# A change to a kernel

A Trainium2 kernel in raw Bass. Each change is traced through the code before it is run; then its result is given, and at the end why.

## The inputs

From the reference program:

~~~python
D_MODEL = 1024
BATCH = 1
SEQ = 128
DEPTH = 2
DEC_BATCH = 1
DEC_SEQ = 256
PAST_LEN = 128
GRID_W = 64
CHUNK = 128
Q_BLOCK = 128
SGU_GROUPS = 4
SGU_WIDTH = 256
MLA_HEADS = 4
MLA_Q_LORA = 256
MLA_KV_LORA = 128
MLA_NOPE = 64
MLA_ROPE = 32
MLA_V = 64
NA_HEADS = 4
NA_HEAD_DIM = 64
NA_WIN_ROWS = 8
NA_WIN_COLS = 16
DIFF_HEADS = 4
DIFF_QK_DIM = 64
DIFF_V_DIM = 2 * DIFF_QK_DIM
N_BRANCHES = 4
PEER_HEADS = 8
PEER_N_KEYS = 128
PEER_N_EXPERTS = PEER_N_KEYS * PEER_N_KEYS
PEER_KEY_DIM = 256
PEER_TOPK = 16
PEER_TOKEN_BLOCK = 128
ROPE_THETA = 10000.0
LN_EPS = 1e-6
NEG_BIG = -1e30
DEEPNORM_ALPHA = (2 * DEPTH) ** 0.25
DEEPNORM_BETA = (8 * DEPTH) ** -0.25
SPLITS = (SGU_WIDTH, SGU_WIDTH,
          MLA_Q_LORA, MLA_KV_LORA, MLA_ROPE,
          NA_HEADS * NA_HEAD_DIM, NA_HEADS * NA_HEAD_DIM, NA_HEADS * NA_HEAD_DIM,
          DIFF_HEADS * 2 * DIFF_QK_DIM, DIFF_HEADS * 2 * DIFF_QK_DIM, DIFF_HEADS * DIFF_V_DIM)
IN_WIDTH = sum(SPLITS)
~~~

The reference program's inputs, by name, type and shape:

~~~text
x_prompt: float32 [1, 128, 1024]
x_sample: float32 [1, 256, 1024]
cache_mla_ckv: float32 [1, 2, 128, 128]
cache_mla_krope: float32 [1, 2, 128, 32]
cache_na_k: float32 [1, 2, 128, 4, 64]
cache_na_v: float32 [1, 2, 128, 4, 64]
cache_diff_k: float32 [1, 2, 128, 4, 128]
cache_diff_v: float32 [1, 2, 128, 4, 128]
c: float32 [1, 1024]
c_ctx: float32 [1024]
w_mod: float32 [2, 1024, 6144]
b_mod: float32 [2, 6144]
w_in: float32 [2, 1024, 3232]
sgu_norm_g: float32 [2, 256]
sgu_w: float32 [2, 4, 128, 128]
sgu_b: float32 [2, 4, 128]
mla_q_norm_g: float32 [2, 256]
mla_w_uq: float32 [2, 256, 384]
mla_kv_norm_g: float32 [2, 128]
mla_w_ukv: float32 [2, 128, 512]
na_rpb: float32 [2, 4, 15, 31]
diff_lambda_q1: float32 [2, 64]
diff_lambda_k1: float32 [2, 64]
diff_lambda_q2: float32 [2, 64]
diff_lambda_k2: float32 [2, 64]
diff_norm_g: float32 [2, 128]
w_branch_a: float32 [2, 256, 1024]
w_branch_b: float32 [2, 256, 1024]
w_branch_c: float32 [2, 256, 1024]
w_branch_d: float32 [2, 512, 1024]
w_gate: float32 [2, 1024, 4096]
b_gate: float32 [2, 4096]
w_out: float32 [2, 1024, 1024]
ln1_g: float32 [2, 1024]
ln1_b: float32 [2, 1024]
peer_w_q: float32 [2, 1024, 2048]
peer_subkeys: float32 [2, 8, 2, 128, 128]
peer_u: float32 [2, 16384, 1024]
peer_v: float32 [2, 16384, 1024]
ln2_g: float32 [2, 1024]
ln2_b: float32 [2, 1024]
~~~

## The kernel

This version passes the check below. Parts that the changes do not touch are left out, as marked.

~~~python
from contextlib import ExitStack
import math
import numpy as np
import concourse.bass as bass
from concourse import mybir
F32 = mybir.dt.float32
I32 = mybir.dt.int32
U32 = mybir.dt.uint32
ALU = mybir.AluOpType
ACT = mybir.ActivationFunctionType
AX = mybir.AxisListType
P = 128
D = 1024
KD = D // P
DEPTH = 2
NT = 3
NTOK = NT * P
GRID_W = 64
EPS = 1e-6
ALPHA = (2 * DEPTH) ** 0.25
HEADS = 4
NOPE, ROPE, MV = 64, 32, 64
MQK = NOPE + ROPE
NA_D = 64
DQK, DV = 64, 128
PH, TOPK, NKEYS = 8, 16, 128
NEXP = NKEYS * NKEYS
KSEL = PH * TOPK
GROUP = 4
STEPS = KSEL // (2 * GROUP)
NEG_BIG = -1e30
LOWEST = -3.0e38
IN_W = 3232
AU, AV, CQ, CKV, KR, NQ, NK, NV, DQ, DK, DVO = 0, 256, 512, 768, 896, 928, 1184, 1440, 1696, 2208, 2720
C_CKV, C_KR, C_NK, C_NV, C_DK, C_DV, C_W = 0, 128, 160, 416, 672, 1184, 1696
OUT_A, OUT_B, OUT_C, OUT_D, OUT_W = 0, 256, 512, 768, 1280
R_SG, R_KVG, R_DG, R_LAM, R_L1G, R_L1B, R_L2G, R_L2B, R_W = 0, 256, 384, 512, 768, 1792, 2816, 3840, 4864
C_BM, C_BG, C_SB, C_QG, C_LI, C_LO, COLS = 0, 48, 80, 84, 86, 88, 89
K_ID, K_ON, K_MA, K_IO, K_C16, K_S16, K_C32, K_S32, K_EPS, K_W = 0, 128, 256, 512, 528, 560, 592, 656, 720, 721
W_SLOT = 4 * 512
W_RING = 4
TT_FIRST = [0, 3, 7, 11]
B_NQ, B_NK, B_DQ, B_DK, TT_BLOCKS = 3, 5, 7, 11, 15
TT_SRC = [[CQ, CQ + 128, CKV], [NQ, NQ + 128, NK, NK + 128],
          [DQ + 128 * i for i in range(4)], [DK + 128 * i for i in range(4)]]
TT_CACHE = {0: [(2, C_CKV)], 1: [(2, C_NK), (3, C_NK + 128)], 3: [(i, C_DK + 128 * i) for i in range(4)]}
HEAD_LIST = [(t, kind, h) for kind in "BCD" for t in range(NT) for h in range(HEADS)]
BRANCH_K = [2, 2, 2, 4]
ROWS = [(w, m) for w, (t, kind, h) in enumerate(HEAD_LIST) for m in range(2 if kind == "D" else 1)]
ROW_OF = {wm: r for r, wm in enumerate(ROWS)}
P_BUFS = 6
HEAD_LAG = 2
def key_blocks(t):
    return [0] if t == 0 else [1, 2, 3]
def spread(ap, axis, n):
    shape = list(ap.shape)
    shape[axis] = n
    return ap.broadcast_to(shape)
def head_step(w):
    scores = [("s", w, m) for m in range(2 if HEAD_LIST[w][1] == "D" else 1)] if w < len(HEAD_LIST) else []
    pt = [("pt", w - HEAD_LAG)] if 0 <= w - HEAD_LAG < len(HEAD_LIST) else []
    o = [("o", w - HEAD_LAG - 1)] if w > HEAD_LAG else []
    return scores, pt + o
GATES_FIRST = [("gate", 0, n) for n in range(4)]
def branch_items(b):
    ot = [("ot", b, k) for k in range(BRANCH_K[b])]
    out = []
    for half in range(2):
        gates = [("gate", b, 4 * half + n) for n in range(4)]
        products = [("br", b, 4 * half + n) for n in range(4)]
        if half == 0:
            out += {0: ot, 3: gates + ot}.get(b, ot + gates) + products
        else:
            out += gates + products
    if b == 3:
        out[len(out) // 2:len(out) // 2] = [("gb", i, q) for i in (0, 1) for q in range(2)]
    return out
def middle_order():
    per = len(HEAD_LIST) // 3
    for w in range(len(HEAD_LIST) + HEAD_LAG + 1):
# ... lines 81 to 83 left out
        if i == 0:
# ... lines 85 to 87 left out
            share = [[] for _ in range(steps)]
            for n, x in enumerate(late):
                share[wait + n * (steps - wait) // len(late)].append(x)
        yield from scores
        yield from share[i]
        yield from rest
MOD_FIRST = [("mod", 0)] + [x for j in range(1, 4) for x in (("mod", j), ("modt", j - 1))] + [("modt", 3)]
PROJ_ORDER = []
for _j in range(7):
    PROJ_ORDER += [("proj", _j, t) for t in range(NT)]
    if _j < 6:
        PROJ_ORDER += [("macc", 4 + _j, 0), ("macc", 4 + _j, 1), ("modt", 4 + _j)]
MOD_LAST = [("mod", 10), ("mod", 11), ("modt", 10), ("modt", 11)]
def plan_items():
    out = [(x, "v") for x in MOD_FIRST]
    out += [(("hT", t, q), "av"[q]) for t in range(NT) for q in range(2)]
    out += [(x, "v" if x[0] == "modt" else "a") for x in PROJ_ORDER if x[0] != "macc"]
    out += [(x, "a") for x in GATES_FIRST]
    out += [(("sgu", t), "v") for t in range(NT)]
    out += [(("tt", t, g), "v" if g == 0 else "a") for t in range(4) for g in range(4) if t < NT or g in TT_CACHE]
    out += [(("mq", t), "v") for t in range(NT)]
    out += [(("kv", b), "a") for b in range(4)]
    out += [(("mqt", t), "v") for t in range(NT)]
    out += [(("mkt", b), "a") for b in range(4)]
    for it in list(middle_order()) + branch_items(3):
        if it[0] == "s":
            t, kind, h = HEAD_LIST[it[1]]
            out.append((it, "v" if kind == "C" and t else "p"))
        else:
            out.append((it, "v" if it[0] in ("o", "br", "mod", "modt") else "a"))
    out += [(("mix", j, t), "v") for j in range(2) for t in range(NT)]
    out += [(x, "a") for x in MOD_LAST]
    out += [(("h2T", t, q), "av"[q]) for t in range(NT) for q in range(2)]
    out += [(("h2", t, q), "av"[q]) for t in range(NT) for q in range(2)]
    out += [(("gb", i, q), "a") for i in (2, 3) for q in range(2)]
    out += [(("pq", c), "av"[c % 2]) for c in range(16)]
    out += [(("ps", t, q), "av"[q % 2]) for t in range(NT) for q in range(4)]
    return out
ITEMS = plan_items()
INDEX = {name: n for n, (name, _) in enumerate(ITEMS)}
EVAC_BY = [who for _, who in ITEMS]
EVAC_COUNT = [sum(w == who for w in EVAC_BY[:n + 1]) for n, who in enumerate(EVAC_BY)]
TOPK_PIECES = 15
BEST_PIECE = 11
STEP_PIECES = [[(1 + n // TOPK_PIECES, n % TOPK_PIECES) for n in range(2 * TOPK_PIECES)
                if n * STEPS // (2 * TOPK_PIECES) == i] for i in range(STEPS)]
SLOTS = []
# ... lines 135 to 150 left out
SLOT_OF = {s: n for n, s in enumerate(SLOTS)}
def last_item(s):
    return {"mod": lambda: ("modt" if 4 <= s[1] < 10 else "mod", s[1]), "in": lambda: ("proj", s[1], NT - 1), "small": lambda: ("kv", 3),
            "gate": lambda: ("gate", s[1], 4 * s[2] + 3), "branch": lambda: ("br", s[1], 4 * s[2] + 3),
            "out": lambda: ("mix", s[1], NT - 1), "pq": lambda: ("pq", 4 * s[1] + 3), "sub": lambda: ("ps", NT - 1, 3)}[s[0]]()
S_UQ, S_UKV, S_SW, S_W = 0, 768, 1280, 1792
def build(nc, a, outs):
    with ExitStack() as ctx:
        def sb(name, words, dt=F32):
            return ctx.enter_context(nc.sbuf_tensor(name, [P, words], dt))
        def sem(name):
            s = ctx.enter_context(nc.semaphore(name))
            return s
        x = sb("x", NT * D)[:, :].rearrange("p (t d) -> p t d", t=NT)
        hT = sb("hT", KD * NTOK)[:, :].rearrange("p (k n) -> p k n", k=KD)
        rows = sb("rows", R_L1G)
        bias = sb("bias", 2 * HEADS * 256)[:, :].rearrange("p (t h n) -> p t h n", t=2, h=HEADS)
        cols = sb("cols", COLS)
        consts = sb("consts", K_W)
        modacc = sb("modacc", 1024)[:, :].rearrange("p (c n) -> p c n", c=2)
        modrow = diag = modacc[:, 0, :]
        modrow2 = modacc[:, 1, :]
        modT = sb("modT", 96)[:, :].rearrange("p (n c) -> p n c", c=2)
        silu = sb("silu", 16)[:, :].rearrange("p (k c) -> p k c", c=2)
        wring = sb("wring", W_RING * W_SLOT)
        stat = sb("stat", 256)
        psum = ctx.enter_context(nc.psum_tensor("psum", [P, 8, 512], F32))
        ident = consts[:, K_ID:K_ID + P]
        ones = consts[:, K_ON:K_ON + P]
        WORK = 31744
        work = sb("work", WORK)
        def region(at, words):
            assert at + words <= WORK
            return work[:, at:at + words]
        proj = region(0, NT * IN_W).rearrange("p (t n) -> p t n", t=NT)
        TTO = NT * IN_W
        TT = region(TTO, TT_BLOCKS * 512).rearrange("p (b n) -> p b n", b=TT_BLOCKS)
# ... lines 188 to 190 left out
        VB = region(o, 4 * 256).rearrange("p (b n) -> p b n", b=4)
        o += 4 * 256
        MQT = region(o, HEADS * NTOK).rearrange("p (h n) -> p h n", h=HEADS)
        o += HEADS * NTOK
        MKT = region(o, HEADS * 512).rearrange("p (h n) -> p h n", h=HEADS)
# ... lines 196 to 198 left out
        MQ = region(o, NT * 384).rearrange("p (t n) -> p t n", t=NT)
        KB = region(o + NT * 384, 4 * 384).rearrange("p (b h n) -> p b h n", b=4, h=HEADS)
        PB = region(o, P_BUFS * 384).rearrange("p (r n) -> p r n", r=P_BUFS)
        o += (NT + 4) * 384
        PT = region(o, 2 * 384).rearrange("p (r b n) -> p r b n", r=2, b=3)
        o += 2 * 384
        xn = region(o, NT * D).rearrange("p (t d) -> p t d", t=NT)
# ... lines 206 to 212 left out
        S = [region(at, 2048).rearrange("p (c n) -> p c n", c=16) for at in (0, WORK - 4096, WORK - 2048)]
# ... lines 214 to 221 left out
        xn2 = region(0, NT * D).rearrange("p (t d) -> p t d", t=NT)
# ... lines 223 to 228 left out
        lnrows = region(o, 2 * D)
# ... lines 230 to 244 left out
        sems = {n: sem(n) for n in names}
# ... lines 246 to 251 left out
        loaded, psum_full, dve_evac, act_evac = (sems[n] for n in names[:4])
        def bank(name):
            return psum[:, INDEX[name] % 8, :]
        def full(eng, name):
            eng.wait_ge(psum_full, INDEX[name] + 1)
        def evacuated(eng, name):
            n = INDEX[name]
            if EVAC_BY[n] == "p":
                eng.wait_ge(sems["probs_ready"], ROW_OF[name[1:]] + 1)
            else:
                eng.wait_ge(dve_evac if EVAC_BY[n] == "v" else act_evac, EVAC_COUNT[n])
        def all_evacuated(eng, names_):
            for who in "va":
                last = [n for n in names_ if EVAC_BY[INDEX[n]] == who]
                if last:
                    evacuated(eng, max(last, key=lambda n: INDEX[n]))
        with nc.Block() as block:
            @block.sync
            def _(sp):
                for t in range(NT):
                    src = a["x_prompt"][0] if t == 0 else a["x_sample"][0, (t - 1) * P:t * P, :]
                    sp.dma_start(x[:, t, :], src).then_inc(setup_loaded, 16)
                sp.dma_start(consts[:, :], a["consts"]).then_inc(setup_loaded, 16)
                sp.dma_start(silu, a["cond"]).then_inc(setup_loaded, 16)
                sp.wait_ge(setup_loaded, 80)
            @block.scalar
            def _(act):
                act.wait_ge(setup_loaded, 80)
                nc.scalar.activation(silu, silu, ACT.Silu).then_inc(setup_done, 1)
            @block.tensor
            def _(pe):
                pe.wait_ge(setup_done, 2)
            @block.vector
            def _(dve):
                nc.vector.memset(experts[:, NT * KSEL:], 0).then_inc(setup_done, 1)
                dve.wait_ge(setup_done, 2)
            @block.gpsimd
            def _(pool):
                pool.wait_ge(setup_done, 2)
        nc.all_engine_barrier()
        with nc.Fori(0, DEPTH) as l:
            with nc.Block() as block:
                @block.sync
                def _(sp):
                    lay = bass.ds(l, 1)
                    def cols_of(name, j, width, k0, nk):
                        w = a[name][lay].rearrange("a (k p) n -> p (a k) n", p=P)
                        return w[:, k0:k0 + nk, j:j + width]
                    for n, s in enumerate(SLOTS):
# ... lines 301 to 309 left out
                        if kind == "small":
                            sp.dma_start(wring[:, base:base + S_W],
                                         a["small"][lay].rearrange("a p n -> p (a n)")).then_inc(ready, 16)
                        elif kind == "sub":
                            sp.dma_start(wring[:, base:base + W_SLOT],
                                         a["subT"][lay].rearrange("a p n -> p (a n)")).then_inc(ready, 16)
                        elif kind == "branch":
                            dst = wring[:, base:base + W_SLOT].rearrange("p (k n) -> p k n", k=4)[:, 0:BRANCH_K[s[1]], :]
                            sp.dma_start(dst, cols_of("w_branch_" + "abcd"[s[1]], 512 * s[2], 512, 0, BRANCH_K[s[1]])).then_inc(ready, 16)
                        else:
                            name = {"mod": "w_mod", "in": "w_in", "gate": "w_gate", "out": "w_out", "pq": "peer_w_q"}[kind]
                            col = (s[1] * 2 + s[2]) * 512 if kind == "gate" else s[1] * 512
                            width = min(512, IN_W - col) if kind == "in" else 512
                            dst = wring[:, base:base + W_SLOT].rearrange("p (k n) -> p k n", k=4)[:, :, 0:width]
                            sp.dma_start(dst, cols_of(name, col, width, 4 * s[-1], 4)).then_inc(ready, 16)
                    sp.wait_ge(sems["ln1_done"], 1)
                    sp.dma_start(lnrows, a["rows"][lay, R_L2G:R_W].broadcast_to([P, 2 * D])).then_inc(loaded, 16)
                    for t in range(NT):
                        sp.wait_ge(sems["x_ready"], t + 1)
# ... lines 329 to 332 left out
                def _(pe):
                    def slot(s, k):
                        n = SLOT_OF[s]
                        pe.wait_ge(w_ready[n % W_RING], 16 * (n // W_RING + 1))
                        base = (n % W_RING) * W_SLOT
                        return wring[:, base:base + W_SLOT].rearrange("p (k n) -> p k n", k=k)
                    def room(name):
                        if INDEX[name] >= 8:
                            evacuated(pe, ITEMS[INDEX[name] - 8][0])
                        return bank(name)
                    def mod_item(it):
                        j = it[1]
                        out = room(it)
                        if it[0] == "mod":
                            w = [slot(("mod", j, k), 4) for k in range(2)]
                            for k in range(KD):
                                last = nc.tensor.matmul(out[0:2, :], silu[:, k, :], w[k // 4][:, k % 4, :],
                                                        start=(k == 0), stop=(k == KD - 1))
                        else:
                            if j < 4 or j >= 10:
                                evacuated(pe, ("mod", j))
                            else:
                                pe.wait_ge(sems["macc_ready"], j - 3)
                            for n in range(4):
                                if j < 4 or j >= 10:
                                    last = nc.tensor.transpose(out[:, 2 * n:2 * n + 2], (modrow2 if j == 11 else modrow)[0:2, n * P:(n + 1) * P], ident[0:2, 0:2])
                                else:
                                    for c in range(2):
                                        last = nc.tensor.matmul(out[:, 2 * n + c:2 * n + c + 1], modacc[:, c, n * P:(n + 1) * P],
                                                                ones[:, 0:1], start=True, stop=True)
                        last.then_inc(psum_full, 1)
                    for it in MOD_FIRST:
                        mod_item(it)
                    def spread_gains(i, q):
                        out = room(("gb", i, q))
                        pe.wait_ge(sems["diag_ready"], 2 * i + q + 1)
                        nc.tensor.matmul(out, ones, diag[:, :], start=True, stop=True).then_inc(psum_full, 1)
                    def transposed(kind, src, ready, count):
                        for t in range(NT):
                            pe.wait_ge(ready, count + t)
                            for q in range(2):
                                out = room((kind, t, q))
                                for k in range(4):
                                    last = nc.tensor.transpose(out[:, k * P:(k + 1) * P],
                                                               src[:, t, (4 * q + k) * P:(4 * q + k + 1) * P], ident)
                                last.then_inc(psum_full, 1)
                    transposed("hT", xn, sems["xn_ready"], 1)
                    all_evacuated(pe, [("hT", t, q) for t in range(NT) for q in range(2)])
                    for it in PROJ_ORDER:
                        if it[0] == "modt":
                            mod_item(it)
                        if it[0] != "proj" or it[2]:
                            continue
                        j = it[1]
                        width = min(512, IN_W - 512 * j)
                        outb = [room(("proj", j, t)) for t in range(NT)]
# ... lines 389 to 399 left out
                    def branch_item(it):
                        b, n = it[1:]
                        if it[0] == "gb":
                            spread_gains(b, n)
                            return
                        out = room(it)
                        if it[0] == "ot":
                            if b in (1, 2):
                                evacuated(pe, ("o", 12 * b - 1))
                            elif b == 3:
                                pe.wait_ge(sems["outs_ready"], 1)
                            else:
                                evacuated(pe, ("sgu", NT - 1))
                            c = [OUT_A, OUT_B, OUT_C, OUT_D][b] + n * P
                            for t in range(NT):
                                last = nc.tensor.transpose(out[:, t * P:(t + 1) * P], proj[:, t, c:c + P], ident)
                        elif it[0] == "gate":
                            w = [slot(("gate", b, n // 4, k), 4) for k in range(2)]
                            for k in range(KD):
                                last = nc.tensor.matmul(out[:, 0:NTOK], w[k // 4][:, k % 4, n % 4 * P:(n % 4 + 1) * P], hT[:, k, :],
                                                        start=(k == 0), stop=(k == KD - 1))
                        else:
                            w = slot(("branch", b, n // 4), 4)
                            all_evacuated(pe, [("ot", b, k) for k in range(BRANCH_K[b])])
                            for k in range(BRANCH_K[b]):
                                last = nc.tensor.matmul(out[:, 0:NTOK], w[:, k, n % 4 * P:(n % 4 + 1) * P], outT[b][:, k, :],
                                                        start=(k == 0), stop=(k == BRANCH_K[b] - 1))
                        last.then_inc(psum_full, 1)
# ... lines 428 to 511 left out
                                last = nc.tensor.matmul(out[:, 0:P if kind == "D" else 64], PT[:, w % 2, i, :], v,
                                                        start=(i == 0), stop=(i == len(blocks) - 1))
# ... lines 514 to 519 left out
                        for half in range(2):
                            w = slot(("out", j, half), 4)
                            for t in range(NT):
                                for k in range(4):
                                    kk = 4 * half + k
                                    last = nc.tensor.matmul(outb[t], mergedT[:, kk, t * P:(t + 1) * P], w[:, k, :],
                                                            start=(kk == 0), stop=(kk == KD - 1))
                                if half == 1:
                                    last.then_inc(psum_full, 1)
                    for it in MOD_LAST:
                        mod_item(it)
                    transposed("h2T", xn2, sems["xn_ready"], NT + 1)
                    for t in range(NT):
                        all_evacuated(pe, [("h2T", t, 0), ("h2T", t, 1)])
                        for q in range(2):
                            out = room(("h2", t, q))
                            for k in range(4):
                                last = nc.tensor.transpose(out[:, k * P:(k + 1) * P], hT[:, 4 * q + k, t * P:(t + 1) * P], ident)
                            last.then_inc(psum_full, 1)
                    for i in (2, 3):
                        for q in range(2):
# ... lines 541 to 563 left out
                def _(act):
                    cond = [0, 1, 1]
                    def taken(ins):
                        return ins.then_inc(act_evac, 1)
                    lay = bass.ds(l, 1)
                    act.dma_start(cols[:, :], a["cols"][lay].rearrange("a p n -> p (a n)")).then_inc(loaded, 16)
                    act.dma_start(rows[:, :], a["rows"][lay, 0:R_L1G].broadcast_to([P, R_L1G])).then_inc(loaded, 16)
                    act.dma_start(cache, a["cache"][lay].rearrange("a p n -> p (a n)")).then_inc(loaded, 16)
                    act.dma_start(bias.rearrange("p t h n -> p (t h n)"),
                                 a["rpb"][lay].rearrange("a p n -> p (a n)")).then_inc(loaded, 16)
                    def take_gains(i, q):
                        full(act, ("gb", i, q))
                        taken(nc.scalar.copy(gains[:, i % 2, q * 512:(q + 1) * 512], bank(("gb", i, q))))
                    def shift_scale(kind, t, q, sh, sc):
                        full(act, (kind, t, q))
                        evacuated(act, ("modt", 3 if kind == "hT" else 9))
                        for k in range(4):
                            n = 4 * q + k
                            last = nc.scalar.activation(hT[:, n, t * P:(t + 1) * P], bank((kind, t, q))[:, k * P:(k + 1) * P],
                                                        ACT.Identity, bias=modT[:, sh + n, cond[t]:cond[t] + 1],
                                                        scale=modT[:, sc + n, cond[t]:cond[t] + 1])
                        taken(last)
                    sq = [0]
                    def square_roots(width, scale):
                        sq[0] += 1
                        act.wait_ge(sems["sqin"], sq[0])
                        nc.scalar.activation(stat[:, 16:16 + width], stat[:, 0:width], ACT.Sqrt,
                                             bias=consts[:, K_EPS:K_EPS + 1], scale=scale).then_inc(sems["sqout"], 1)
                    square_roots(NT, 1.0)
                    for t in range(NT):
# ... lines 594 to 604 left out
                    def branch_item(it):
                        b, n = it[1:]
                        if it[0] == "gb":
                            take_gains(b, n)
                            return
                        full(act, it)
                        if it[0] == "ot":
                            if n == 0 and b >= 2:
                                full(act, ("o", 12 * b - 1))
                            taken(nc.scalar.copy(outT[b][:, n, :], bank(it)[:, 0:NTOK]))
                        elif it[0] == "gate":
                            i = 8 * b + n
                            if 4 <= i < 12:
                                evacuated(act, ("br", 0, i - 4))
                            elif i >= 12:
                                act.wait_ge(sems["merge_done"], i - 11)
                            else:
                                act.wait_ge(sems["bias_ready"], 1)
                            nc.scalar.activation(sg[:, n % 4, :], bank(it)[:, 0:NTOK], ACT.Exp, scale=-1.0,
                                                 bias=cols[:, C_BG + i:C_BG + i + 1]).then_inc(sems["sigmoid_exp"], 1)
                            act.wait_ge(sems["sigmoid_exp"], i + 1)
                            taken(nc.scalar.add(sg[:, n % 4, :], sg[:, n % 4, :], 1.0))
                    for it in GATES_FIRST:
                        branch_item(it)
                    act.wait_ge(sems["lam_in"], 1)
                    nc.scalar.activation(stat[:, 48:50], stat[:, 46:48], ACT.Exp).then_inc(sems["lam_out"], 1)
                    act.wait_ge(sems["new_ready"], 1)
                    for i, (c, width) in enumerate([(CKV, 128), (KR, 32), (NK, 256), (NV, 256), (DK, 512), (DVO, 512)]):
# ... lines 633 to 653 left out
                    for it in middle_order():
# ... lines 655 to 662 left out
                        if it[0] == "s":
# ... lines 664 to 672 left out
                            ins = nc.scalar.activation(PB[:, r % P_BUFS, 0:nk], src, ACT.Exp, bias=stat[:, 64 + r:65 + r],
                                                       scale=scale, accum_out=stat[:, 112 + r:113 + r])
                            ins.then_inc(sems["probs_ready"], 1)
                        elif it[0] == "pt":
                            full(act, it)
                            if w >= 2:
                                full(act, ("o", w - 2))
                            taken(nc.scalar.copy(PT[:, w % 2, 0:nk // P, :],
                                                 bank(it)[:, 0:nk].rearrange("p (b n) -> p b n", n=P)))
                    full(act, ("o", len(HEAD_LIST) - 1))
                    act.dma_start(lnrows, a["rows"][lay, R_L1G:R_L2G].broadcast_to([P, 2 * D])).then_inc(loaded, 16)
                    square_roots(NT * HEADS, 1.0 / DV)
                    for it in branch_items(3):
                        if it[0] != "br":
                            branch_item(it)
                    full(act, ("gb", 1, 1))
                    for it in MOD_LAST:
                        j = it[1]
                        full(act, it)
                        if it[0] == "mod":
                            taken(nc.scalar.copy((modrow2 if j == 11 else modrow)[0:2, :], bank(it)[0:2, :]))
                        else:
                            for n in range(4):
                                last = nc.scalar.activation(modT[:, 4 * j + n, :], bank(it)[:, 2 * n:2 * n + 2], ACT.Identity,
                                                            bias=cols[:, C_BM + 4 * j + n:C_BM + 4 * j + n + 1])
                            taken(last)
                    for t in range(NT):
                        square_roots(1, 1.0)
                        square_roots(1, 1.0)
                        if t:
                            shift_scale("h2T", t - 1, 0, 24, 32)
                    shift_scale("h2T", NT - 1, 0, 24, 32)
                    for t in range(NT):
                        full(act, ("h2", t, 0))
                        taken(nc.scalar.copy(h2[:, t, 0:512], bank(("h2", t, 0))))
                    for i in (2, 3):
                        for q in range(2):
                            take_gains(i, q)
                    for c in range(0, 16, 2):
                        full(act, ("pq", c))
                        taken(nc.scalar.copy(qT[:, c, :], bank(("pq", c))[:, 0:NTOK]))
                    for t in range(NT):
                        for q in (0, 2):
                            full(act, ("ps", t, q))
                            taken(nc.scalar.copy(S[t][:, 4 * q:4 * q + 4, :],
                                                 bank(("ps", t, q)).rearrange("p (c n) -> p c n", n=P)))
                    def softmax_exp(t):
                        act.wait_ge(sems["best_ready"], t + 1)
                        gt = gates[:, t * KSEL:(t + 1) * KSEL]
                        nc.scalar.activation(gt, gt, ACT.Exp).then_inc(sems["gate_exp"], 1)
                    def expert_gelus(t, i):
                        for g in range(2):
                            act.wait_ge(sems["dots_ready"], i * (2 * GROUP) + GROUP * (2 * STEPS * t + g + 1))
                            nc.scalar.activation(acts[:, GROUP * g:GROUP * (g + 1)], dots[:, GROUP * g:GROUP * (g + 1)],
                                                 ACT.Gelu).then_inc(sems["gelu_ready"], 1)
# ... lines 728 to 739 left out
                def _(dve):
                    cond = [0, 1, 1]
                    steps = [0]
                    dve_step = sems["dve_step"]
                    def step(ins):
                        steps[0] += 1
                        ins.then_inc(dve_step, 1)
                    def sync():
                        dve.wait_ge(dve_step, steps[0])
                    def link(ins):
                        step(ins)
                        sync()
                    def taken(ins):
                        return ins.then_inc(dve_evac, 1)
                    sq = [0]
                    def roots(width):
                        sync()
                        sq[0] += 1
                        dve.sem_inc(sems["sqin"], 1)
                        dve.wait_ge(sems["sqout"], sq[0])
                        link(nc.vector.reciprocal(stat[:, 32:32 + width], stat[:, 16:16 + width]))
                    bn = stat[:, 160:256]
                    def mean_var(slot_, src, width):
                        nb = (width + 511) // 512
                        part = bn[:, 12 * (slot_ % 3):12 * (slot_ % 3) + 6 * nb]
                        for i in range(nb):
                            step(nc.vector.bn_stats(part[:, 6 * i:6 * i + 6], src[:, i * (width // nb):(i + 1) * (width // nb)]))
                        sync()
                        link(nc.vector.bn_aggr(bn[:, 36 + 2 * slot_:38 + 2 * slot_], part))
                        step(nc.vector.tensor_copy(stat[:, slot_:slot_ + 1], bn[:, 37 + 2 * slot_:38 + 2 * slot_]))
                    def normalised(dst, ts, ready):
                        for i, t in enumerate(ts):
                            nc.vector.tensor_scalar(dst[:, t, :], x[:, t, :], bn[:, 36 + 2 * i:37 + 2 * i], stat[:, 32 + i:33 + i],
                                                    ALU.subtract, ALU.mult).then_inc(ready, 1)
                    def diagonals(pair):
                        for i in pair:
# ... lines 776 to 790 left out
                    normalised(xn, range(NT), sems["xn_ready"])
                    dve.wait_ge(loaded, 64)
                    for lo in (8, 32):
                        step(nc.vector.tensor_scalar(cols[:, C_BM + lo:C_BM + lo + 8], cols[:, C_BM + lo:C_BM + lo + 8], 1.0, None, ALU.add))
# ... lines 795 to 797 left out
                    def mod_products(j, half):
# ... lines 799 to 813 left out
                        if half == 1:
                            sync()
                            dve.sem_inc(sems["macc_ready"], 1)
                    def mod_item(it):
                        j = it[1]
                        full(dve, it)
                        if it[0] == "mod":
                            if j:
                                full(dve, ("modt", j - 1))
                            taken(nc.vector.tensor_copy(modrow[0:2, :], bank(it)[0:2, :]))
                        else:
                            taken(nc.vector.tensor_tensor(modT[:, 4 * j:4 * j + 4, :],
                                                          bank(it)[:, 0:8].rearrange("p (n c) -> p n c", c=2),
                                                          spread(cols[:, C_BM + 4 * j:C_BM + 4 * j + 4].unsqueeze(2), 2, 2), ALU.add))
                    for it in MOD_FIRST:
                        mod_item(it)
                    def shift_scale(kind, t, sh, sc):
                        full(dve, (kind, t, 1))
                        evacuated(dve, ("modt", 3 if kind == "hT" else 9))
                        for k in range(4):
                            n = 4 + k
                            last = nc.vector.tensor_scalar(hT[:, n, t * P:(t + 1) * P], bank((kind, t, 1))[:, k * P:(k + 1) * P],
                                                           modT[:, sc + n, cond[t]:cond[t] + 1],
                                                           modT[:, sh + n, cond[t]:cond[t] + 1], ALU.mult, ALU.add)
                        taken(last)
# ... lines 839 to 872 left out
                    dve.sem_inc(sems["new_ready"], 1)
                    def rotate(dst, src, t, groups, half, kc, ks):
                        cs = spread(consts[:, kc + (t - 1) * half:kc + t * half].unsqueeze(1), 1, groups)
                        sn = spread(consts[:, ks + (t - 1) * half:ks + t * half].unsqueeze(1), 1, groups)
                        x1, x2 = src[:, :, 0:half], src[:, :, half:2 * half]
                        bufs = [hold[:, i * groups * half:(i + 1) * groups * half].rearrange("p (g n) -> p g n", g=groups)
                                for i in range(4)]
                        for b_, (u, v) in zip(bufs, [(x1, cs), (x2, sn), (x2, cs), (x1, sn)]):
                            step(nc.vector.tensor_tensor(b_, u, v, ALU.mult))
                        sync()
                        step(nc.vector.tensor_tensor(dst[:, :, 0:half], bufs[0], bufs[1], ALU.subtract))
                        return nc.vector.tensor_tensor(dst[:, :, half:2 * half], bufs[2], bufs[3], ALU.add)
# ... lines 885 to 945 left out
                    def branch_item(it):
                        b, n = it[1:]
                        evacuated(dve, ("gate", b, n))
                        link(nc.vector.reciprocal(sg[:, n % 4, :], sg[:, n % 4, :]))
                        full(dve, it)
                        dst = mergedT[:, n, :] if b == 0 else sg[:, n % 4, :]
                        taken(nc.vector.tensor_tensor(dst, bank(it)[:, 0:NTOK], sg[:, n % 4, :], ALU.mult))
                        if b:
                            evacuated(dve, it)
                            nc.vector.tensor_tensor(mergedT[:, n, :], mergedT[:, n, :], sg[:, n % 4, :], ALU.add)\
                                .then_inc(sems["merge_done"], 1)
                    for it in middle_order():
# ... lines 958 to 981 left out
                        elif it[0] == "pt":
# ... lines 983 to 987 left out
                            if kind == "D":
# ... lines 989 to 991 left out
                                nc.vector.scalar_tensor_tensor(out=p1, in0=p1, scalar=stat[:, 112 + r:113 + r], in1=p2,
                                                               op0=ALU.mult, op1=ALU.add).then_inc(sems["weights_ready"], 1)
                        else:
                            r = ROW_OF[(w, 0)]
# ... lines 996 to 1024 left out
                    dve.sem_inc(sems["merged_ready"], 1)
                    def residual(t, j, src, gain):
                        xs = x[:, t, 512 * j:512 * (j + 1)]
                        tb = tmp if gain < 2 else y[:, 1, 512 * j:512 * (j + 1)]
                        first = nc.vector.tensor_tensor(tb, src, gains[:, gain % 2, 512 * j:512 * (j + 1)], ALU.mult)
                        return first, (lambda: nc.vector.scalar_tensor_tensor(out=xs, in0=xs, scalar=ALPHA, in1=tb,
                                                                              op0=ALU.mult, op1=ALU.add))
                    all_evacuated(dve, [("gb", i, q) for i in (0, 1) for q in range(2)])
                    def take_mix(j, t):
                        full(dve, ("mix", j, t))
                        first, second = residual(t, j, bank(("mix", j, t)), cond[t])
                        taken(first)
                        evacuated(dve, ("mix", j, t))
                        link(second())
                    for j in range(2):
                        for t in range(NT):
                            take_mix(j, t)
                    def affine(ts, ready):
                        for t in ts:
                            step(nc.vector.tensor_tensor(x[:, t, :], x[:, t, :], lnrows[:, 0:D], ALU.mult))
                        sync()
                        for t in ts:
                            ins = nc.vector.tensor_tensor(x[:, t, :], x[:, t, :], lnrows[:, D:2 * D], ALU.add)
                            if ready is None:
                                step(ins)
                            else:
                                ins.then_inc(ready, 1)
                    def layer_norm(ts):
                        for i, t in enumerate(ts):
                            mean_var(i, x[:, t, :], D)
                        roots(len(ts))
                        for i, t in enumerate(ts):
                            step(nc.vector.tensor_scalar(x[:, t, :], x[:, t, :], bn[:, 36 + 2 * i:37 + 2 * i], stat[:, 32 + i:33 + i],
                                                         ALU.subtract, ALU.mult))
                        sync()
                    dve.wait_ge(loaded, 80)
                    for t in range(NT):
                        layer_norm([t])
                        affine([t], None)
                        sync()
                        mean_var(0, x[:, t, :], D)
                        roots(1)
                        normalised(xn2, [t], sems["xn_ready"])
                        if t:
                            shift_scale("h2T", t - 1, 24, 32)
                    dve.sem_inc(sems["ln1_done"], 1)
                    shift_scale("h2T", NT - 1, 24, 32)
# ... lines 1072 to 1078 left out
                    for t in range(NT):
                        for q in (1, 3):
                            full(dve, ("ps", t, q))
                            taken(nc.vector.tensor_copy(S[t][:, 4 * q:4 * q + 4, :],
                                                        bank(("ps", t, q)).rearrange("p (c n) -> p c n", n=P)))
                    def top16(n, src, vals, idxs):
                        for c in range(n):
                            step(nc.vector.max(vals(c)[:, 0:8], src(c)))
# ... lines 1087 to 1165 left out
                    def expert_step(t, i):
                        for g in range(2):
                            for j in range(GROUP * g, GROUP * (g + 1)):
                                dve.wait_ge(gotU[j], l * per_layer + i * 16 + 16 * (STEPS * t + 1))
                                nc.vector.tensor_tensor_reduce(ringU[:, j, :], ringU[:, j, :], h2[:, t, :], 1.0, 0.0,
                                                               ALU.mult, ALU.add, dots[:, j:j + 1]).then_inc(sems["dots_ready"], 1)
                        for g in range(2):
                            dve.wait_ge(sems["gelu_ready"], i * 2 + (2 * STEPS * t + g + 1))
# ... lines 1174 to 1181 left out
                            for j in range(GROUP * g, GROUP * (g + 1)):
                                dve.wait_ge(acc_done, i * 10 + (10 * STEPS * t + 10 + 5 * g + 1 + j - GROUP * g))
                                nc.vector.scalar_tensor_tensor(out=y[:, 0, :], in0=ringV[:, j, :], scalar=wts[:, j:j + 1],
                                                               in1=y[:, 0, :], op0=ALU.mult, op1=ALU.add).then_inc(acc_done, 1)
                    for t in range(NT):
                        step(nc.vector.memset(y[:, 0, :], 0.0))
# ... lines 1188 to 1193 left out
                        else:
                            with dve.Fori(0, STEPS) as i:
                                expert_step(t, i)
                        dve.wait_ge(acc_done, 10 * STEPS * (t + 1) + 10)
                        all_evacuated(dve, [("gb", i, q) for i in (2, 3) for q in range(2)])
                        for j in range(2):
                            first, second = residual(t, j, y[:, 0, 512 * j:512 * (j + 1)], 2 + cond[t])
                            link(first)
                            link(second())
                        layer_norm([t])
                        dve.wait_ge(loaded, 96)
                        affine([t], sems["x_ready"])
                    dve.wait_ge(sems["x_ready"], NT)
                @block.gpsimd
                def _(pool):
                    for t in range(NT):
                        with pool.Fori(0, STEPS) as i:
                            for g in range(2):
                                for ring, table, got in ((ringU, "peer_u", gotU), (ringV, "peer_v", gotV)):
                                    if table == "peer_u":
# ... lines 1214 to 1225 left out
_OUTS = [(1, 128, 1024), (1, 256, 1024), (2, 128, 128), (2, 128, 32), (2, 128, 256), (2, 128, 256), (2, 128, 512), (2, 128, 512)]
_SHAPES = [(1, 128, 1024), (1, 256, 1024), (1, 2, 128, 128), (1, 2, 128, 32), (1, 2, 128, 4, 64), (1, 2, 128, 4, 64),
           (1, 2, 128, 4, 128), (1, 2, 128, 4, 128)]
def shape_constants():
# ... lines 1230 to 1235 left out
    c[:, K_MA:K_MA + 256] = np.tile(np.where(inside, 0.0, NEG_BIG), (2, 4))
# ... lines 1237 to 1257 left out
    cols = cat([colT(v["b_mod"], 48), colT(v["b_gate"], 32), v["sgu_b"].transpose(0, 2, 1), colT(v["mla_q_norm_g"], 2), fixed], 2)
# ... lines 1259 to 1276 left out
def kernel(**inputs):
    import concourse.bacc as _bacc
    from concourse.bass_utils import run_bass_kernel_spmd as _run
    nc = _bacc.Bacc("TRN2", target_bir_lowering=False, num_devices=1)
    arrays = {f"in_{n}": w for n, w in layouts({k: np.asarray(w) for k, w in inputs.items()}).items()}
    a = {n[3:]: nc.dram_tensor(n, w.shape, F32, kind="ExternalInput").ap() for n, w in arrays.items()}
    outs = [nc.dram_tensor(f"out_{i}", s, F32, kind="ExternalOutput").ap() for i, s in enumerate(_OUTS)]
    build(nc, a, outs)
    r = _run(nc, [arrays], core_ids=[0])
    return tuple(r.results[0][f"out_{i}"].reshape(s) for i, s in enumerate(_SHAPES))
~~~

## The check

Each version is built for the chip and then run in the instruction-level simulator with its race detector on. The run must end, and the outputs must be finite and agree with the reference within bounds. A version can fail by a data race, a semaphore race, a deadlock, NaN or inf, wrong values, a read of memory that it has not written, or a refusal by the build. The simulator fills memory that was never written with NaN and refuses most reads of bytes that still belong to an earlier tile. The race detector takes semaphore waits and drains, with what follows from them, as order. Queue order serves between TensorE's matmuls and transposes, except in the row-tile case below; on another engine it does not order a compute instruction's write after an earlier compute instruction's read, whatever the distance. It also counts as data races, when nothing orders them, two engines on one PSUM bank and 32-partition quadrant, reads included; two matmuls from different row tiles of one tiling mode into one bank and quadrant; and two Pool instructions in which different Q7 cores both read or both write the same 16 partitions, the cores being counted from each operand's start partition. A wait on an engine's compute instruction covers its earlier compute instructions. Most reads of SBUF or PSUM bytes last written under another tensor's name are refused, padding included.

## Change 1, to the kernel above

~~~diff
--- before.py
+++ after.py
@@ -97,7 +97,7 @@
     PROJ_ORDER += [("proj", _j, t) for t in range(NT)]
     if _j < 6:
         PROJ_ORDER += [("macc", 4 + _j, 0), ("macc", 4 + _j, 1), ("modt", 4 + _j)]
-MOD_LAST = [("mod", 10), ("mod", 11), ("modt", 10), ("modt", 11)]
+MOD_LAST = [[("mod", 10)], [("mod", 11), ("modt", 10)], [("modt", 11)]]
 def plan_items():
     out = [(x, "v") for x in MOD_FIRST]
     out += [(("hT", t, q), "av"[q]) for t in range(NT) for q in range(2)]
@@ -116,8 +116,8 @@
         else:
             out.append((it, "v" if it[0] in ("o", "br", "mod", "modt") else "a"))
     out += [(("mix", j, t), "v") for j in range(2) for t in range(NT)]
-    out += [(x, "a") for x in MOD_LAST]
-    out += [(("h2T", t, q), "av"[q]) for t in range(NT) for q in range(2)]
+    for t in range(NT):
+        out += [(("h2T", t, q), "av"[q]) for q in range(2)] + [(x, "a") for x in MOD_LAST[t]]
     out += [(("h2", t, q), "av"[q]) for t in range(NT) for q in range(2)]
     out += [(("gb", i, q), "a") for i in (2, 3) for q in range(2)]
     out += [(("pq", c), "av"[c % 2]) for c in range(16)]
@@ -367,8 +367,8 @@
                         out = room(("gb", i, q))
                         pe.wait_ge(sems["diag_ready"], 2 * i + q + 1)
                         nc.tensor.matmul(out, ones, diag[:, :], start=True, stop=True).then_inc(psum_full, 1)
-                    def transposed(kind, src, ready, count):
-                        for t in range(NT):
+                    def transposed(kind, src, ready, count, ts):
+                        for t in ts:
                             pe.wait_ge(ready, count + t)
                             for q in range(2):
                                 out = room((kind, t, q))
@@ -376,7 +376,7 @@
                                     last = nc.tensor.transpose(out[:, k * P:(k + 1) * P],
                                                                src[:, t, (4 * q + k) * P:(4 * q + k + 1) * P], ident)
                                 last.then_inc(psum_full, 1)
-                    transposed("hT", xn, sems["xn_ready"], 1)
+                    transposed("hT", xn, sems["xn_ready"], 1, range(NT))
                     all_evacuated(pe, [("hT", t, q) for t in range(NT) for q in range(2)])
                     for it in PROJ_ORDER:
                         if it[0] == "modt":
@@ -526,9 +526,10 @@
                                                             start=(kk == 0), stop=(kk == KD - 1))
                                 if half == 1:
                                     last.then_inc(psum_full, 1)
-                    for it in MOD_LAST:
-                        mod_item(it)
-                    transposed("h2T", xn2, sems["xn_ready"], NT + 1)
+                    for t in range(NT):
+                        transposed("h2T", xn2, sems["xn_ready"], NT + 1, [t])
+                        for it in MOD_LAST[t]:
+                            mod_item(it)
                     for t in range(NT):
                         all_evacuated(pe, [("h2T", t, 0), ("h2T", t, 1)])
                         for q in range(2):
@@ -685,23 +686,26 @@
                     for it in branch_items(3):
                         if it[0] != "br":
                             branch_item(it)
-                    full(act, ("gb", 1, 1))
-                    for it in MOD_LAST:
-                        j = it[1]
-                        full(act, it)
-                        if it[0] == "mod":
-                            taken(nc.scalar.copy((modrow2 if j == 11 else modrow)[0:2, :], bank(it)[0:2, :]))
-                        else:
-                            for n in range(4):
-                                last = nc.scalar.activation(modT[:, 4 * j + n, :], bank(it)[:, 2 * n:2 * n + 2], ACT.Identity,
-                                                            bias=cols[:, C_BM + 4 * j + n:C_BM + 4 * j + n + 1])
-                            taken(last)
+                    def last_mods(t):
+                        for it in MOD_LAST[t]:
+                            j = it[1]
+                            full(act, it)
+                            if it[0] == "mod":
+                                full(act, ("gb", 1, 1))
+                                taken(nc.scalar.copy((modrow2 if j == 11 else modrow)[0:2, :], bank(it)[0:2, :]))
+                            else:
+                                for n in range(4):
+                                    last = nc.scalar.activation(modT[:, 4 * j + n, :], bank(it)[:, 2 * n:2 * n + 2], ACT.Identity,
+                                                                bias=cols[:, C_BM + 4 * j + n:C_BM + 4 * j + n + 1])
+                                taken(last)
                     for t in range(NT):
                         square_roots(1, 1.0)
                         square_roots(1, 1.0)
                         if t:
                             shift_scale("h2T", t - 1, 0, 24, 32)
+                            last_mods(t - 1)
                     shift_scale("h2T", NT - 1, 0, 24, 32)
+                    last_mods(NT - 1)
                     for t in range(NT):
                         full(act, ("h2", t, 0))
                         taken(nc.scalar.copy(h2[:, t, 0:512], bank(("h2", t, 0))))
@@ -1040,11 +1044,9 @@
                         for t in range(NT):
                             take_mix(j, t)
                     def affine(ts, ready):
-                        for t in ts:
-                            step(nc.vector.tensor_tensor(x[:, t, :], x[:, t, :], lnrows[:, 0:D], ALU.mult))
-                        sync()
-                        for t in ts:
-                            ins = nc.vector.tensor_tensor(x[:, t, :], x[:, t, :], lnrows[:, D:2 * D], ALU.add)
+                        for i, t in enumerate(ts):
+                            ins = nc.vector.scalar_tensor_tensor(out=x[:, t, :], in0=x[:, t, :], scalar=stat[:, 32 + i:33 + i],
+                                                                 in1=lnrows[:, D:2 * D], op0=ALU.mult, op1=ALU.add)
                             if ready is None:
                                 step(ins)
                             else:
@@ -1054,8 +1056,8 @@
                             mean_var(i, x[:, t, :], D)
                         roots(len(ts))
                         for i, t in enumerate(ts):
-                            step(nc.vector.tensor_scalar(x[:, t, :], x[:, t, :], bn[:, 36 + 2 * i:37 + 2 * i], stat[:, 32 + i:33 + i],
-                                                         ALU.subtract, ALU.mult))
+                            step(nc.vector.scalar_tensor_tensor(out=x[:, t, :], in0=x[:, t, :], scalar=bn[:, 36 + 2 * i:37 + 2 * i],
+                                                                in1=lnrows[:, 0:D], op0=ALU.subtract, op1=ALU.mult))
                         sync()
                     dve.wait_ge(loaded, 80)
                     for t in range(NT):
@@ -1200,8 +1202,8 @@
                             first, second = residual(t, j, y[:, 0, 512 * j:512 * (j + 1)], 2 + cond[t])
                             link(first)
                             link(second())
+                        dve.wait_ge(loaded, 96)
                         layer_norm([t])
-                        dve.wait_ge(loaded, 96)
                         affine([t], sems["x_ready"])
                     dve.wait_ge(sems["x_ready"], NT)
                 @block.gpsimd
~~~

### Trace

**Step 1. The hunks in order.**
- `MOD_LAST` becomes three lists: [mod10], [mod11, modt10], [modt11].
- `plan_items` interleaves h2T pairs with these lists, which changes INDEX, banks (`INDEX % 8`) and EVAC_COUNT.
- `transposed` takes `ts`; hT passes `range(NT)`.
- PE runs h2T for one t, then `MOD_LAST[t]`.
- ACT gets `last_mods(t)`, called after each `shift_scale`; `full(act, ("gb", 1, 1))` moves before each mod copy.
- `affine` becomes one x*stat[32+i]+lnrows[D:2D].
- `layer_norm` ends in (x-mean)*lnrows[0:D].
- `dve.wait_ge(loaded, 96)` moves ahead of `layer_norm([t])`.

**Step 2. Do the plan and PE emit in one order?** Let mix(0,0) have index N.
- mix holds N..N+5, h2T00 N+6, h2T01 N+7, mod10 N+8.
- h2T10 N+9, h2T11 N+10, mod11 N+11, modt10 N+12.
- h2T20 N+13, h2T21 N+14, modt11 N+15, and h2(0,0) N+16.

PE loops t=0: two transposes, mod10. t=1: two, mod11, modt10. t=2: two, modt11. The sequence matches, so `wait_ge(psum_full, INDEX+1)` means the named item. The total is still ten items, so later banks do not move.

**Step 3. Evacuation counts.** The plan's "a" order is h2T00, mod10, h2T10, mod11, modt10, h2T20, modt11, h2(0,0). In ACT, t=1 does `shift_scale(...0...)` then `last_mods(0)`. t=2 does h2T10, mod11, modt10. After the loop come h2T20 and modt11. It is identical. DVE increments for h2T01, h2T11, h2T21 in order. Every `evacuated` count names the right instruction.

**Step 4. Does bank reuse stay guarded?** `room` asks for the item eight back. mod10 waits for mix(0,0), h2T10 for mix(0,1), modt10 for N+4, h2T20 for N+5. h2T21 waits for h2T00 (ACT), modt11 for h2T01 (DVE), h2(0,0) for mod10 (ACT). Other live items sit in different banks, so no two engines share a bank unordered.

**Step 5. Is there a cycle?**
- DVE t=0 raises `sqin` twice. ACT answers at once, as it no longer stops for mods. `xn_ready` reaches NT+1 = 4 and PE does h2T0 and mod10.
- DVE t=1 gets both roots, then `xn_ready` 5. ACT then takes h2T00 and mod10. PE emits h2T1 and mod11, and modt10 after `evacuated(pe, ("mod", 10))`, which ACT meets without needing modt10.
- DVE t=1 takes h2T01 and enters t=2. ACT answers its two roots only after mod10, which PE issued before h2T1, so there is no circle.
- At t=2 `xn_ready` 6 comes before DVE takes h2T11. ACT takes h2T10, mod11, modt10. PE finishes h2T2 and modt11, whose `mod` 11 wait ACT has met. ACT ends with h2T20 and modt11.

No wait points backwards.

**Step 6. Weight slots.** mod10 still precedes mod11 and both precede pq, as before. `last_item` for mod 10 and 11 names the mod item. Lines 135 to 150, which build SLOTS, are left out; nothing printed there is changed.

**Step 7. Can ACT overwrite modrow too early?** `modrow` is `diag`, read by PE for gb(1,1). The moved `full(act, ("gb", 1, 1))` stands immediately before the copy, in both mod items. It also covers the older modacc matmuls on PE, and DVE's diag write that preceded the gb read through `diag_ready`. modrow2 is a separate half, so mod11's copy cannot hit modrow while modt10 reads it. Each modt on PE waits for its own mod.

**Step 8. modT.** ACT writes columns 40..47 while ACT and DVE read 24..39 for h2T. These bytes are disjoint, and `evacuated(..., ("modt", 9))` covers the reads.

**Step 9. Who reads 40..47?** The gain diagonals for i = 2, 3 do. In the old order, DVE's `sqout` wait also came after ACT's modt11 write. Now modt11 follows ACT's last root, so that side order is gone. Does another line order it? PE's h2 items require only N+8..N+13 and the h2T evacuations, none covering N+15. A wait inside `diagonals`, or beside its call in lines 1072 to 1078, has to do it. Those lines are left out. No fault can be read from the printed code, and this remains the open risk. Overwriting diag after modt10 and modt11 read their rows depends on the same unseen place.

**Step 10. Arithmetic of the norm.** Before: ((x-m)*r)*g + b. After: (x-m)*g, then *r + b. With `ts=[t]`, i is 0: the mean is bn[36:37] and r is stat[32:33], written by the linked `reciprocal` in `roots(1)`. Only rounding differs. lnrows holds gain first, bias second, as the old `affine` used them.

**Step 11. Operands.** `scalar_tensor_tensor` takes [128,1024] in0 and in1 in SBUF from partition 0 and a [P,1] fp32 scalar, the form already used in `residual` with an immediate scalar. The Trainium skill ("VectorE: DVE Perf Modes") allows a [P,1] scalar operand and warns of quadrant mismatch and of stale same-engine reads. All operands start in quadrant 0. The reads of x after layer_norm are behind `sync()`.

**Step 12. Later life of stat[32].** Its new reader is `affine`. In LN1 `step(ins)` and `sync()` precede the next `roots`. In LN2 the reader increments only `x_ready`. The next tile's `reciprocal` writes stat[32]; is that read ordered? `mean_var` issues stepped `bn_stats` afterwards and calls `sync()`, and a wait on a compute instruction covers earlier compute instructions of its engine. That closes the write after read, as do the linked residuals before it.

**Step 13. lnrows.** LN1's first read follows `dve.wait_ge(loaded, 80)`. LN2's gain is now read inside `layer_norm`, behind the moved wait on 96. The overwriting SP load waits for `ln1_done`, raised after all LN1 affines were synced. Could waiting earlier hang? SP's load needs ln1_done and the weight slots, whose last items are pq and ps work that needs no `x_ready`.

**Step 14. hT and xn2.** ACT writes hT after `full(h2T)`, which is later on PE than all gate reads. PE's h2 reads wait on `all_evacuated` for that t. xn2 writes follow DVE's full mix, hence PE's earlier reads.

**Step 15. Weighing.** No printed line fails. The riskiest new access in view is `affine`'s late read of stat[32], closed by `sync()` in `mean_var`. The remaining doubt is a data race on modT 40..47 if the unseen diagonal code lacks a modt11 wait. The forecast is a pass.

Verdict before the run: it passes the check (chance of passing: 77 in 100).

### Result

The version passed the check.

## Why change 1 passed

A near version failed with a data race:

~~~text
RaceCondition: Single-core race (core 0)
READ(work) without proper synchronization with prior op WRITE(work) that updates loaded to 96, but this READ only waited on loaded >= 80. The prior op is SDMA packets on HWDGE queue of SP (qSPDynamicHW) engines 0,1,2,3,4,5,6,7,8,9,10,11,12,13,14,15 (#83 on engine 0).
Prior Instruction I-562 :  SP DMACopy out=[dt.float32@work_set+22400:[[31744, 128], [1, 2048]], R64[SP_bcreg0_lo:SP_bcreg0_hi]] in=[dt.float32@in_rows_set:R[SP_tmp_560][[0, 128], [1, 2048]], R64[SP_bcreg0_lo:SP_bcreg0_hi]] queue=qSPDynamicHW mode=Copy oob_is_err=True cce_op=AluOpType.bypass single_packet=False ant_dge_precooked=True  update:S[loaded]+=16
[cut]
~~~

From that version to this one:

~~~diff
--- before.py
+++ after.py
@@ -1203,6 +1203,6 @@
                             link(first)
                             link(second())
+                        dve.wait_ge(loaded, 96)
                         layer_norm([t])
-                        dve.wait_ge(loaded, 96)
                         affine([t], sems["x_ready"])
                     dve.wait_ge(sems["x_ready"], NT)
~~~

The easiest place to break is the first read of the second norm's gain. `layer_norm` now multiplies by `lnrows[:, 0:D]`, so it needs the gain row, which previously only `affine` read. For the final norm those bytes come from SP's load of `R_L2G:R_W` into `lnrows`. That load is the sixth counted on `loaded`: the four ACT loads give 64, `R_L1G:R_L2G` gives 80 and this one gives 96. The line `dve.wait_ge(loaded, 96)` now stands before `layer_norm([t])`, so the read follows the full landing.

The near version kept that wait between `layer_norm([t])` and `affine`. Its message names a READ of `work` that "only waited on loaded >= 80" and a prior SP DMACopy of 2048 words per partition that updates `loaded` to 96. The width fits `lnrows`. The reader is not named, but it is likely the new `scalar_tensor_tensor` in `layer_norm`. Only the place of the wait differs between the two.

The rule comes from the message. The Trainium skill's "DMA: Bandwidth & Descriptors" agrees: only the full completion count shows that the data landed. In the first norm, `dve.wait_ge(loaded, 80)` already precedes the read, and `ln1_done` holds SP's overwrite back.

On a chip. No chip run of this version is shown, and a pass in the simulator leaves that open.

The trace in hindsight. The forecast was right. Step 13 decided it: it saw the gain read move into `layer_norm`, "behind the moved wait on 96", and closed the reverse order with `ln1_done`. Step 15 ranked the read of `stat[:, 32...]` as riskiest, though the near run points to the `lnrows` read.

Step 9 is false in "Overwriting diag after modt10 and modt11 read their rows depends on the same unseen place". `diag` is `modacc[:, 0, :]`, while modt11 reads `modrow2`, the other half. DVE's `full` on h2T21 waits for `psum_full` N+15, which covers modt10 at N+12.

Step 9's doubt about modT 40..47 rested on left-out lines; the pass settles it for the simulator. Step 6 also rested on left-out slot lines. The other indices, banks and counts recount correctly.

To carry over. When an algebraic fusion moves a loaded operand into an earlier helper, check at every call that the wait for that load's full count precedes the helper, especially where a second load refills the same buffer.
